# A change to a kernel

A Trainium2 kernel in raw Bass. Each change is traced through the code before it is run; then its result is given, and at the end why.

## The inputs

From the reference program:

~~~python
D_MODEL = 1024
BATCH = 1
SEQ = 256
DEPTH = 2
MIX_WIDTH = D_MODEL
RWKV_WIDTH = MIX_WIDTH // 2
HEAD_SIZE = 64
RWKV_HEADS = RWKV_WIDTH // HEAD_SIZE
DECAY_LORA = 64
AAA_LORA = 64
MV_LORA = 32
GATE_LORA = 128
RWKV_COLS = 3 * RWKV_WIDTH + DECAY_LORA + AAA_LORA + GATE_LORA
POOL_WIDTH = MIX_WIDTH - RWKV_WIDTH
POOL_WINDOWS = (2, 4, 8, 16)
POOL_GROUP = POOL_WIDTH // len(POOL_WINDOWS)
IN_COLS = RWKV_COLS + POOL_WIDTH
GN_EPS = 64e-5
NORM_EPS = 1e-6
N_KEYS = 128
N_EXPERTS = N_KEYS * N_KEYS
PEER_HEADS = 8
PEER_QDIM = 256
PEER_HALF = PEER_QDIM // 2
PEER_TOPK = 16
TOK_BLOCK = 128
N_A_LAYERS = DEPTH // 2
N_B_LAYERS = DEPTH - N_A_LAYERS
D_RNN = D_MODEL
LRU_HEADS = 4
LRU_BLOCK = D_RNN // LRU_HEADS
CONV_WIDTH = 4
LRU_C = 8.0
MLA_HEADS = 16
QK_NOPE = 64
QK_ROPE = 32
V_HEAD = 64
Q_LORA = 384
KV_LORA = 256
ROPE_THETA = 10000.0
Q_BLOCK = 128
ATTN_SCALE = 1.0 / math.sqrt(QK_NOPE + QK_ROPE)
N_EXPERTS_2 = N_KEYS * N_KEYS
PEER_HALF_2 = PEER_QDIM // 2
def setup_inputs(seed=0):
    out = dict(first_inputs(seed))
    for name, value in second_inputs(seed + 1).items():
        if name != "x":
            out[name + "_2"] = value
    return out
def setup_inputs(seed=0):
    import zlib
    import numpy as np
    out = dict(_drawn_inputs(seed))
    spreads = {}
    factors = {'ln1_g': 4.77,
     'w_up': 5.05,
     'a0': 3.014,
     'a_up': 3.254,
     'vres_down': 5.455,
     'vres_mu': 6.845,
     'vres_v0': 5.183,
     'vres_up': 5.301,
     'k_k': 43.416,
     'k_a': 4.692,
     'r_k': 3.383,
     'lnx_g': 23.485,
     'lnx_b': 21.514,
     'pool_scale': 5.471,
     'ln2_g': 3.833,
     'lnf_g': 3.636,
     'norm_mix_g_2': 2.712,
     'norm_ffn_g_2': 3.09,
     'lru_ba_2': 8.0,
     'lru_bx_2': 5.598,
     'kv_ada_b_2': 5.929,
     'kv_norm_g_2': 8.0,
     'mla_kv_latent_g_2': 7.328,
     'mla_q_latent_g_2': 8.0,
     'final_g_2': 7.761}
    for name, (base, spread) in spreads.items():
        noise = np.random.default_rng([zlib.crc32(name.encode()), seed]).standard_normal(out[name].shape)
        drawn = base * np.exp(spread * noise) if base else spread * noise
        out[name] = __import__('jax').numpy.asarray(drawn.astype(out[name].dtype))
    for name, factor in factors.items():
        out[name] = (out[name] * factor).astype(out[name].dtype)
    return out
~~~

## The kernel

This version passes the check below. Parts that the changes do not touch are left out, as marked.

~~~python
from contextlib import ExitStack, contextmanager
import numpy as np
import concourse.bass as bass
from concourse import mybir
F32 = mybir.dt.float32
F32R = mybir.dt.float32r
U32 = mybir.dt.uint32
I32 = mybir.dt.int32
ALU = mybir.AluOpType
ACT = mybir.ActivationFunctionType
AX = mybir.AxisListType
P = 128
T = 256
D = 1024
DC = D // P
# ... lines 16 to 20 left out
HEADS = 8
# ... lines 22 to 33 left out
SPL = 2
# ... lines 35 to 58 left out
SEGS = {}
# ... lines 60 to 72 left out
        for name, count in mix + [(f"q{l}", 16)]:
# ... lines 74 to 84 left out
TAKEN = {}
_e = 0
for _name in SEGS:
    TAKEN[_name] = _e
# ... lines 89 to 99 left out
FOLDS_BEFORE = [0, 0, 48, 96, 160]
# ... lines 101 to 103 left out
POOL_LOWERS = TT * STEPS // 2
ONES_AT = STEPS + PAIRS + 5
def by_pool(k):
    return k % 2 == 1 and k < TT * STEPS
SMALL = {"mix0": 64, "mix1": 128, "mix2": 144, "mix3": 176}
NORMS_BEFORE = {"out0": 1, "out1": 3, "lout": 6, "wo": 8}
HSPLIT = {"ffn0": 3, "ffn1": 6, "ffn2": 9, "ffn3": 13, "wo": 11}
EB = 4
# ... lines 112 to 117 stand in the diff
PRODUCTS = []
for _name in ("LT", "L", "L2T", "T1T", "T2T", "At", "Bt", "Kt", "Vt",
              "Z0", "X1", "XT1", "Z1", "X2", "XT2", "Gm", "Z2", "X3", "XT3", "Z3", "X4", "XT4", "Z4", "XT5",
              "XA", "U0", "RpT", "Q", "W", "Y"):
    PRODUCTS += [(_name, 0), (_name, 1)]
# ... lines 123 to 145 left out
class Seen:
    def __init__(self, eng, chain):
        self.eng, self.chain_sem, self.base, self.here = eng, chain, {}, None
    def __call__(self, sem, k=1):
# ... lines 150 to 152 left out
        else:
            i, per, got = self.here
            got[sem.name] = got.get(sem.name, 0) + k
            at = self.base.get(sem.name, 0) + got[sem.name]
            self.eng.wait_ge(sem, at if i is None else i * per[sem.name] + at)
# ... lines 158 to 162 left out
    def link(self, ins, sem=None):
        sem = sem or self.chain_sem
        ins.then_inc(sem, 1)
        self(sem)
# ... lines 167 to 176 left out
            self.base[s] = self.base.get(s, 0) + turns * k
def build(nc, x_in_dram, w_tiles, u_tiles, v_tiles, params, consts, lora, lru_w, mla_w, mla_uv, keys_t, pool_inv,
          positions, out):
    with ExitStack() as ctx:
        def sb(name, shape, dt=F32):
# ... lines 182 to 187 stand in the diff
        t_lo = sb("t_lo", [P, SPL, D], F32R)
# ... lines 189 to 194 stand in the diff
        mods = sb("mods", [P, 48])
        mod_kv = sb("mod_kv", [P, 16])
        gain = sb("gain", [P, DC])
        c_act = sb("c_act", [P, 2, DC])
        acc = sb("acc", [P, D])
# ... lines 200 to 202 left out
        ps = ctx.enter_context(nc.psum_tensor("ps", [P, 8, 512], F32))
        row_sums = lambda bank: ps[:, bank:bank + 3:2, 0:1].rearrange("p t one -> p (t one)")
        rinv_all = ps[:, 2, 0:T]
        ident, ones, head_ones, iota = (cst[:, k, :] for k in range(4))
        def pcol(name):
            a, n = PCOLS[name]
            return par[:, a:a + n]
        def carve(spec):
            at, got = 0, {}
# ... lines 212 to 238 left out
        wide = carve([("w", (DC, T))])["w"]
# ... lines 240 to 269 left out
        SC_SLOT = TK_SLOT - TT * 16 * P // T
        assert SC_SLOT > STEPS + PAIRS + 2 and TK_SLOT > LATE > SC_SLOT + 2 and (LATE + 1) % EB == 0 and KEYS - LATE == GROUPS + 1
        tk = carve([("w", (DC, T)), ("keys", (16, P)), ("q", (16, T)), ("gap", (SC_SLOT * T - 8192,)),
# ... lines 273 to 312 left out
        hi_done = sem("hi_done")
        lo_done = sem("lo_done")
# ... lines 315 to 317 left out
        tile_used = sem("tile_used")
        taken = sem("taken")
# ... lines 320 to 329 left out
        row_turned = sem("row_turned")
# ... lines 331 to 338 left out
        rinv_wide = sem("rinv_wide")
        lat_squares = sem("lat_squares")
        squares_added = sem("squares_added")
        lat_sums = sem("lat_sums")
        ms_ready = sem("ms_ready")
        root = sem("root")
# ... lines 345 to 350 stand in the diff
        lora_in = sem("lora_in")
        lora_mm = sem("lora_mm")
        dec_out = sem("dec_out")
        a_out = sem("a_out")
        gate_out = sem("gate_out")
        vres_mm = sem("vres_mm")
# ... lines 357 to 442 left out
        def _(sp):
# ... lines 444 to 450 left out
            for name, (first, count, source, s0) in SEGS.items():
                def load(n, j, k, i, name=name, source=source, s0=s0):
# ... lines 453 to 456 left out
                    else:
                        sp.wait_ge(lo_done, n - RAW + 1)
# ... lines 459 to 470 left out
                if name == "in0":
# ... lines 472 to 477 left out
                    for t in range(16):
                        if t < RAW:
                            sp.wait_ge(lo_done, count - RAW + t + 1)
# ... lines 481 to 493 left out
            for c in range(DC):
                sp.wait_ge(fin, c + 1)
                sp.dma_start(out[:, c, :], wide[:, c, :]).then_inc(out_done, 16)
            sp.wait_ge(out_done, 16 * DC)
        @block.gpsimd
        def _(pool):
# ... lines 500 to 508 left out
            def lower_halves(l):
                first = SEGS[f"u{l}"][0]
                for k in range(1, TT * STEPS, 2):
# ... lines 512 to 515 left out
                    pool.wait_ge(hi_done, j + 1)
                    pool.tensor_tensor(t_lo[:, j % SPL, :], raw[:, j % RAW, :], t_hi[:, j % SPL, :].bitcast(F32),
                                       ALU.subtract).then_inc(lo_by_pool, 1)
# ... lines 519 to 533 left out
            def moving_averages(l):
                zp, inv = rk["zp"], rk["inv"]
                pool.wait_ge(taken, TAKEN[f"in{l}"] + SEGS[f"in{l}"][1])
# ... lines 537 to 556 left out
                pool.tensor_tensor(rk["bonus"], rk["bonus"], rk["gate"], ALU.mult).then_inc(gate_bonus, 1)
            for l in range(4):
# ... lines 559 to 575 left out
                else:
                    pool.dma_start(ml["posi"].bitcast(I32), positions[0:1, :].broadcast_to([P, T])).then_inc(pos_in, 16)
# ... lines 578 to 581 left out
                    pool.dma_start(arena[:, a:a + 64 * P].rearrange("p (m k) -> p m k", k=P), mla_w).then_inc(small_in, 16)
                    pool.dma_start(ml["uv"], mla_uv).then_inc(small_in, 16)
                pool.wait_ge(h_split, DC * HSPLIT[f"ffn{l}"])
                pool.dma_start(tk["keys"], keys_t[l]).then_inc(keys_in, 16)
# ... lines 586 to 590 left out
        def _(act):
            seen = Seen(act, chains["act"])
            def upper(n, j, i, name):
                early = (FIRST if name == "in0" else FIRST + 16) // RAW
                turn = (j // RAW + 1 + early) if i is None else i + (j // RAW + 1 + early)
                act.wait_ge(loaded[j % RAW], turn * 16)
                if j >= SPL:
                    act.wait_ge(tile_used, n - SPL + 1)
                act.copy(t_hi[:, j % SPL, :], raw[:, j % RAW, :]).then_inc(hi_done, 1)
            def ahead(name):
                first = SEGS[name][0]
                upper(first, first, None, name)
# ... lines 603 to 617 stand in the diff
                    upper(n, j, i, name)
                    take_out(k, j % 2).then_inc(taken, 1)
                tiles_in_loops(act, first + 2, count - 2, step)
                for k in (count - 2, count - 1):
                    act.wait_ge(tile_used, first + k + 1)
                    take_out(k, (first + k) % 2).then_inc(taken, 1)
                    if then:
                        upper(first + k + 2, first + k + 2, None, then)
            def at(k):
                return bass.ds(k, 1) if not isinstance(k, int) else slice(k, k + 1)
            def square_of(c):
                act.activation(wide[:, c, :], x[:, c, :], ACT.Square).then_inc(squares, 1)
# ... lines 630 to 633 left out
            def norm(bank=2):
                seen(sumsq)
                act.activation(root_of_row, row_sums(bank), ACT.Sqrt, scale=1.0 / D, bias=eps[:, 0:1]).then_inc(root, 1)
            def modulate(shift):
                for c in range(DC):
                    seen(normed)
                    act.activation(h_hi[:, c, :], wide[:, c, :], ACT.Identity, bias=shift[:, c:c + 1]).then_inc(h_up, 1)
            def split_upper(ready):
                for c in range(DC):
                    seen(ready)
                    act.copy(h_hi[:, c, :], wide[:, c, :]).then_inc(h_up, 1)
            def rwkv(l):
# ... lines 646 to 650 left out
                def beside(p):
                    if p + s == 1:
                        act.wait_ge(taken, got + 1)
                        act.activation(rw[0:64, 12, :], rw[0:64, 12, :], ACT.Tanh).then_inc(lora_in, 1)
                    if p + s == 2:
                        act.wait_ge(taken, got + 2)
                        act.activation(rw[:, 13, :], rw[:, 13, :], ACT.Sigmoid).then_inc(lora_in, 1)
                    if 1 <= p <= 4:
                        g = p - 1
                        act.wait_ge(taken, got + s + p)
# ... lines 661 to 663 left out
                    if p == 3:
                        seen(lora_mm)
                        for g in range(G4):
                            ins = act.activation(rk["dec"][:, g, :], quarter(2, g), ACT.Sigmoid,
                                                 bias=pcol(f"w0{l}")[:, g:g + 1])
                        ins.then_inc(dec_out, 1)
                    elif p == 4:
                        for g in range(G4):
                            ins = act.activation(rk["a"][:, g, :], quarter(4, g), ACT.Sigmoid,
                                                 bias=pcol(f"a0{l}")[:, g:g + 1])
                        seen.link(ins, a_out)
                    elif p == 5:
                        for g in range(G4):
                            ins = act.activation(rk["kp"][:, g, :], rk["a"][:, g, :], ACT.Identity, bias=gain[:, g:g + 1],
                                                 scale=k_a[:, g:g + 1])
                        ins.then_inc(kp_in, 1)
                    elif p == 6:
                        if l:
                            seen(vres_mm)
                            for g in range(G4):
                                ins = act.activation(rk["R"][:, g, :], quarter(2, g), ACT.Sigmoid,
                                                     bias=pcol("vres_v0")[:, g:g + 1])
# ... lines 686 to 689 left out
                    elif p == 8:
                        seen(cum_ready)
                        act.activation(rk["Pc"], rk["A"], ACT.Exp, scale=-DECAY).then_inc(decays, 1)
# ... lines 693 to 695 left out
                    elif p == 10:
                        of = lambda b: b.rearrange("p g (c t) -> p (g c) t", t=CH)
                        act.wait_ge(decays, 3 * l + 2)
                        act.copy(of(rk["Pprev"])[:, :, 1:], of(rk["Pc"])[:, :, 0:CH - 1]).then_inc(decays, 1)
# ... lines 700 to 705 left out
                for k in range(count):
# ... lines 707 to 709 left out
                    act.wait_ge(tile_used, n + 1)
                    if 14 <= m < 18:
                        act.wait_ge(taken, got + k)
                        act.copy(rk["zp"][:, m - 14, 16:], ps[:, n % 2, 0:T]).then_inc(taken, 1)
# ... lines 714 to 720 left out
                act.copy(pairs(rk["bonus"]), ps[:, 2:4, :]).then_inc(bonus_out, 1)
# ... lines 722 to 725 left out
                for g in range(G4):
                    ins = act.activation(rk["bonus"][:, g, :], rk["bonus"][:, g, :], ACT.Identity,
                                         bias=pcol(f"lnx_b{l}")[:, g:g + 1])
# ... lines 729 to 732 left out
                for g in range(G4):
                    ins = act.activation(rk["gate"][:, g, :], rk["gate"][:, g, :], ACT.Identity,
                                         scale=pcol(f"lnx_g{l}")[:, g:g + 1])
                ins.then_inc(gate_gained, 1)
                seen(pool_mm)
                for g in range(G4):
                    act.activation(h_hi[:, 4 + g, :], pooled_sums(g), ACT.Identity,
                                   scale=pcol(f"pool_scale{l}")[:, g:g + 1]).then_inc(h_up, 1)
# ... lines 741 to 746 left out
                for c in range(G4):
                    seen(mix_ready)
                    act.copy(h_hi[:, c, :], wide[:, c, :]).then_inc(h_up, 1)
            def chunks(l):
                def out_of(name, k):
                    act.wait_ge(pe_blk, l * PAIR_STEPS + NTH[name, k] + 1)
                    act.copy(pair_at[k][name], pair_bank(NTH[name, k] % 8)).then_inc(blk_copied, 1)
# ... lines 754 to 756 left out
            def lru():
# ... lines 758 to 787 left out
                act.activation(sp[:, 1, :], sp[:, 1, :], ACT.Ln, bias=ones[:, 0:1]).then_inc(sp_b, 1)
                for k in range(count):
# ... lines 790 to 792 left out
                    act.wait_ge(tile_used, n + 1)
                    to = lr["rp"][:, k, 3:] if k < 8 else lr["gate"][:, k - 8, :]
                    act.copy(to, ps[:, n % 2, 0:T]).then_inc(taken, 1)
# ... lines 796 to 821 left out
                act.wait_ge(taken, got + 16)
                for c in range(DC):
                    act.activation(lr["gate"][:, c, :], lr["gate"][:, c, :], ACT.Gelu).then_inc(gelu_out, 1)
                ahead("lout")
                split_upper(mix_ready)
            def attention():
                pairs = lambda v, j: v[:, 2 * j:2 * j + 2, :].rearrange("p a t -> p (a t)")
                def take(to, bank):
                    seen(kv_mm)
                    act.copy(to, ps[:, bank, :]).then_inc(kv_out, 1)
# ... lines 832 to 841 left out
                def turned(h):
                    seen(pt_mm)
                    act.copy(ml["pT"][:, h % 2].rearrange("p a t -> p (a t)"), ps[:, 4 + h % 2, :]).then_inc(pt_out, 1)
                def attended(j):
                    seen(av_mm)
                    act.copy(h_hi[:, j, :], ps[:, 6, 0:T]).then_inc(av_up, 1)
# ... lines 848 to 851 left out
                for k in range(3):
                    if k == 0:
                        upper(first + 2, first + 2, None, "dq")
                    act.wait_ge(tile_used, first + k + 1)
                    act.copy(ml["cq"][:, k, :], ps[:, (first + k) % 2, 0:T]).then_inc(taken, 1)
# ... lines 857 to 886 left out
            def modulate_for(which, then):
                first = SEGS[then][0]
                if which == "mix0":
                    act.wait_ge(x_in, 16)
                    for c in range(DC):
                        square_of(c)
                    norm()
                    ahead(then)
                    modulate(mods[:, 0:8])
# ... lines 896 to 905 stand in the diff
                        squares_from(arena_free, 0)
                    else:
                        squares_from(x_new, DC * (0 if which == "mix1" else 2))
                    norm(4 if which == "mix2" else 2)
                    if which == "kv":
                        modulate(mod_kv[:, 0:8])
                    else:
                        modulate(mods[:, 0:8])
# ... lines 914 to 921 left out
            def weights(l, m):
                act.wait_ge(away_done, GROUPS * l + m + 1)
                for q in range(4):
                    t = 8 * m + 4 + q
                    ins = act.activation(hot_cols[m % 2][:, 4 + q, :], hot_cols[m % 2][:, 4 + q, :], ACT.Relu,
                                         bias=sel[:, 2, t:t + 1], scale=minus_w[:, 4 * m + q:4 * m + q + 1])
                ins.then_inc(weighted, 1)
            def tiles_and_hots(l):
# ... lines 930 to 932 left out
                for k in range(LATE, KEYS):
                    b = (first + k) % 2
                    if k + 2 < KEYS:
                        upper(first + k + 2, first + k + 2, None, name)
                    elif k + 2 == KEYS:
                        upper(below, below, None, f"v{l}")
                    else:
                        act.wait_ge(tile_used, first + k + 1)
                    act.activation(ps[:, b, 0:T], ps[:, b, 0:T], ACT.Gelu).then_inc(act_up, 1)
# ... lines 942 to 949 stand in the diff
                        act.copy(tk["sc"][:, tt, 4 * b:4 * b + 4, :].rearrange("p a k -> p (a k)"),
                                 ps[:, 2 + b, :]).then_inc(score_out, 1)
                name = f"u{l}"
                first = SEGS[name][0]
                def gelu(k):
                    act.wait_ge(taken, TAKEN[name] + k + 1)
                    act.activation(act_slot(k, None), act_slot(k, None), ACT.Gelu).then_inc(lifted, 1)
                for k in range(2, LATE + 2):
                    if k == SC_SLOT + 2:
                        seen(ranked)
                    act.wait_ge(tile_used, first + k - 1)
                    act.copy(act_slot(k - 2, None), by_quads(ps[:, (first + k) % 2, T:2 * T])).then_inc(copied, 1)
                    upper(first + k, first + k, None, name)
                    if k in (SOFT + 3, STEPS + SOFT + 3):
                        seen(sm_in)
                        act.activation(tk["e"][:, 2], tk["e"][:, 2], ACT.Exp).then_inc(sm_exp, 1)
# ... lines 966 to 978 left out
                def upper_gated(k, i, j):
                    act.copy(by_quads(wa_hi[:, j % 4, :]), act_slot(k, i)).then_inc(wah, 1)
# ... lines 981 to 987 left out
                act.wait_ge(tile_used, first + KEYS)
# ... lines 989 to 993 left out
            act.activation(c_act[:, 0, :], pcol("c0"), ACT.Silu).then_inc(c_ready, 1)
            act.activation(c_act[:, 1, :], pcol("c1"), ACT.Silu).then_inc(c_ready, 1)
            for l in range(4):
                if l == 3:
                    modulate_for("kv", "dkv")
                    attention()
                else:
                    modulate_for(f"mix{l}", ("in0", "in1", "lin")[l])
                    if l < 2:
                        rwkv(l)
# ... lines 1004 to 1010 stand in the diff
                    norm()
        @block.vector
        def _(dve):
            seen = Seen(dve, chains["dve"])
            link = seen.link
            tts, ts, stt, cp = dve.tensor_tensor, dve.tensor_scalar, dve.scalar_tensor_tensor, dve.tensor_copy
            def lower(n, j, name):
                dve.wait_ge(hi_done, n + 1)
                tts(t_lo[:, j % SPL, :], raw[:, j % RAW, :], t_hi[:, j % SPL, :].bitcast(F32),
                    ALU.subtract).then_inc(lo_done, 1)
            def ahead(name):
                first = SEGS[name][0]
                lower(first, first, name)
                lower(first + 1, first + 1, name)
            def lowers(name):
                first, count = SEGS[name][:2]
# ... lines 1027 to 1034 stand in the diff
                    dve.wait_ge(squares, DC * NORMS_BEFORE[name] + c + 1)
                    return tts(wide[:, 0, :], wide[:, 0, :], wide[:, c, :], ALU.add)
                for k in range(2, count):
                    lower(first + k, first + k, name)
# ... lines 1039 to 1052 stand in the diff
                if a >= 48:
                    return tts(mod_kv[:, a - 48:b - 48], ps[:, bank, a:b], pcol("kv_ada_b")[:, a - 48:b - 48], ALU.add)
                return tts(mods[:, a:b], ps[:, bank, a:b], bias[:, a:b], ALU.add)
            def modulation(l, groups, bank, turned):
                dve.wait_ge(row_turned, TURNED[l - 1] + turned)
                link(add_bias(l, groups, bank), mod_ready)
# ... lines 1059 to 1100 left out
            def fold_late(l, g, kc, i):
                at = FOLDS_BEFORE[l] * 8 + 64 * g + 16 * (kc // 2 + 1)
                dve.wait_ge(ada_in[kc % 2], at if i is None else i * 64 + at)
# ... lines 1104 to 1112 left out
            def inverse_root():
                seen(root)
                dve.reciprocal(rinv_of_row, root_of_row).then_inc(rinv_rows, 1)
            def scaled_by(to, g, c, done):
                stt(to[:, c, :], x[:, c, :], g[:, c:c + 1], rinv_all, ALU.mult, ALU.mult).then_inc(done, 1)
            def modulated(shift):
                def lower_of(c):
                    seen(h_up)
                    stt(h_lo[:, c, :], wide[:, c, :], shift[:, c:c + 1], h_hi[:, c, :].bitcast(F32), ALU.add, ALU.subtract)\
                        .then_inc(h_split, 1)
                for c in range(DC):
                    scaled_by(wide, gain, c, normed)
                    if c >= 2:
# ... lines 1126 to 1137 stand in the diff
                    dve.wait_ge(row_turned, TURNED[0] + 3)
                    link(add_bias(1, [2], 5))
                if then != "dq":
                    inverse_root()
                    seen(rinv_wide)
                modulated(shift)
                if then == "in1":
                    dve.wait_ge(row_turned, TURNED[0] + 4)
                    link(add_bias(1, [3], 5))
                if then != "dq":
                    lower(first + 1, first + 1, then)
            def split_lower():
                for c in range(DC):
                    seen(h_up)
                    tts(h_lo[:, c, :], wide[:, c, :], h_hi[:, c, :].bitcast(F32), ALU.subtract).then_inc(h_split, 1)
            def rwkv(l):
# ... lines 1154 to 1165 left out
                ts(gain[:, 0:4], pcol(f"k_a{l}"), -1.0, 1.0, ALU.mult, ALU.add).then_inc(omu_ready, 1)
# ... lines 1167 to 1171 left out
                def beside(p):
# ... lines 1173 to 1178 left out
                    elif p == 6:
                        seen(kp_in)
                        dve.wait_ge(taken, TAKEN[name] + s + 4)
                        link(tts(kp, kp, k_in, ALU.mult))
                    elif p == 7:
                        dve.wait_ge(taken, TAKEN[name] + s + 6)
                        reach(0)
                        reach(1)
                    elif p == 8:
                        dve.wait_ge(taken, TAKEN[name] + s + 8)
                        reach(2)
                        reach(3).then_inc(bonus_in, 1)
                    elif p == 9:
# ... lines 1192 to 1194 left out
                        cp(spread(rk["y"]), hn[:, 2, :].unsqueeze(2).broadcast_to([P, 2 * HEADS, CH])).then_inc(kk_inv, 1)
# ... lines 1196 to 1206 left out
                    elif p == 14:
                        tts(rk["B"], rk["B"], Pinv, ALU.mult)
                        if l:
                            seen(vres_out)
                            dve.wait_ge(taken, TAKEN[name] + s + 12)
# ... lines 1212 to 1217 left out
                for k in range(count):
# ... lines 1219 to 1223 left out
                    if not 14 <= m < 18:
                        m = min(m, 14)
                        seen(zm_done)
                        stt(rw[:, m, 1:], ps[:, n % 2, 0:T - 1], mu[:, m:m + 1], rw[:, m, 1:], ALU.mult, ALU.add)\
                            .then_inc(taken, 1)
# ... lines 1229 to 1231 left out
                dve.wait_ge(taken, TAKEN[name] + count)
# ... lines 1233 to 1288 left out
                def read_out(k):
                    cp(chunks_of(rk["y"], k), pair_bank(NTH["Y", k] % 8)).then_inc(state_out, 1)
# ... lines 1291 to 1306 left out
                for b in range(2):
                    seen(mean_mm)
                    stt(y[:, b], ps[:, 2 + b, :], -1.0 / 64, y[:, b], ALU.mult, ALU.add).then_inc(centred, 1)
                def pooled_lower(b):
                    seen(h_up, 2)
                    for g in (2 * b, 2 * b + 1):
                        stt(h_lo[:, 4 + g, :], pooled_sums(g), pcol(f"pool_scale{l}")[:, g:g + 1],
                            h_hi[:, 4 + g, :].bitcast(F32), ALU.mult, ALU.subtract).then_inc(h_split, 1)
                pooled_lower(0)
                seen(gate_gained)
                for b in range(2):
                    seen(var_in)
                    tts(y[:, b], y[:, b], halves(rk["gate"])[:, b], ALU.mult)
                seen(var_root)
                link(dve.reciprocal(hn[:, 2, :], hn[:, 1, :]))
                cp(spread(d1), hn[:, 2, :].unsqueeze(2).broadcast_to([P, 2 * HEADS, CH])).then_inc(var_inv, 1)
# ... lines 1323 to 1325 left out
                for b in range(2):
                    link(tts(y[:, b], y[:, b], ps[:, 2 + b, :], ALU.mult))
                    for g in (2 * b, 2 * b + 1):
                        tts(wide[:, g, :], rk["y"][:, g, :], rk["bonus"][:, g, :], ALU.add).then_inc(mix_ready, 1)
                for c in range(G4):
                    seen(h_up)
                    tts(h_lo[:, c, :], wide[:, c, :], h_hi[:, c, :].bitcast(F32), ALU.subtract).then_inc(h_split, 1)
                if l == 0:
                    dve.wait_ge(row_turned, 6)
                    add_bias(0, [4, 5], 6)
                else:
                    modulation(1, [4, 5], 6, 6)
            def lru():
                rp, xc, ig, tau, sp = (lr[n] for n in ("rp", "xc", "ig", "tau", "sp"))
                first, count = SEGS["lin"][:2]
                got = TAKEN["lin"]
                w = lambda k, c: pcol("conv_w")[:, 8 * k + c:8 * k + c + 1]
                def conv(c):
                    dve.wait_ge(taken, got + c + 1)
                    link(ts(xc[:, c, :], rp[:, c, 0:T], w(0, c), pcol("conv_b")[:, c:c + 1], ALU.mult, ALU.add))
                    for k in range(1, 4):
                        ins = stt(xc[:, c, :], rp[:, c, k:k + T], w(k, c), xc[:, c, :], ALU.mult, ALU.add)
# ... lines 1348 to 1350 left out
                def one_less(half):
# ... lines 1352 to 1354 left out
                    stt(tau[:, some, :], lr["sq"][:, some, :], 1.0, tau[:, some, :], ALU.add, ALU.mult).then_inc(beta_in, 1)
# ... lines 1356 to 1366 left out
                tts(sp[:, 0, :], sp[:, 0, :], pcol("lam"), ALU.max).then_inc(sp_a, 1)
# ... lines 1368 to 1391 left out
                for c in range(DC):
                    seen(gelu_out)
                    tts(wide[:, c, :], lr["gate"][:, c, :], lr["hs"][:, c, :], ALU.mult).then_inc(mix_ready, 1)
                modulation(2, [2, 3, 4, 5], 4, 6)
                split_lower()
            def attention():
# ... lines 1398 to 1435 left out
                dve.wait_ge(taken, TAKEN["dkv"] + 4)
# ... lines 1437 to 1442 left out
                dve.wait_ge(taken, TAKEN["dq"] + 3)
# ... lines 1444 to 1586 left out
            def gates(l):
# ... lines 1588 to 1599 left out
                def activated(k):
# ... lines 1601 to 1603 left out
                    tts(act_slot(k, None), by_quads(ps[:, b, 0:T]), act_slot(k, None), ALU.mult).then_inc(taken, 1)
                def gate(m):
                    dve.wait_ge(gates_t, GROUPS * l + m + 1)
                    dve.wait_ge(taken, TAKEN[name] + LATE + m + 1)
# ... lines 1608 to 1635 left out
            def experts_out(l):
# ... lines 1637 to 1639 left out
                def lower_gated(k, s, i, j):
                    dve.wait_ge(wah, k + (1 + KEYS * l))
                    tts(by_quads(wa_lo[:, j % 4, :]), act_slot(s, i), by_quads(wa_hi[:, j % 4, :].bitcast(F32)),
                        ALU.subtract).then_inc(wal, 1)
# ... lines 1644 to 1679 left out
                dve.wait_ge(tile_used, first + KEYS)
# ... lines 1681 to 1693 left out
            for l in range(4):
                if l == 3:
                    norm(pcol("kv_g"), mod_kv[:, 8:16], mod_kv[:, 0:8], "dkv")
                    attention()
                else:
                    if l == 0:
                        first_norm()
                    elif l == 1:
                        norm(pcol("mix_g1"), mods[:, 8:16], mods[:, 0:8], "in1")
                    else:
                        norm(pcol("mix_g2"), mods[:, 8:16], mods[:, 0:8], "lin")
                    if l < 2:
# ... lines 1706 to 1714 stand in the diff
                if l == 1:
                    inverse_root()
                    seen(rinv_wide)
                    for c in range(DC):
                        scaled_by(x, pcol("lnf_g"), c, arena_free)
                    seen(arena_free, DC)
                elif l == 3:
                    inverse_root()
                    seen(rinv_wide)
                    for c in range(DC):
                        scaled_by(wide, pcol("final_g"), c, fin)
        @block.tensor
        def _(pe):
            seen = Seen(pe, None)
            mm = pe.matmul
            def products(name, a=0, b=None, fresh=False, chunks=range(DC), midway=None):
                first, count = SEGS[name][:2]
                def step(n, j, k, i, fresh=False):
                    pe.wait_ge(lo_done if fresh else hi_done, n + 1)
                    if not (TAKEN[name] == 0 and i is None and k < 2):
                        pe.wait_ge(taken, k + (TAKEN[name] - 1))
                    o = ps[:, j % 2, 0:T]
                    hi = t_hi[:, j % SPL, :].rearrange("p (c m) -> p c m", c=DC)
                    lo = t_lo[:, j % SPL, :].rearrange("p (c m) -> p c m", c=DC)
                    for m, c in enumerate(chunks):
                        if fresh:
                            if midway and m == 2:
                                midway()
                            seen(h_split)
                        mm(o, hi[:, c, :], h_hi[:, c, :], start=(m == 0), stop=False)
                        mm(o, hi[:, c, :], h_lo[:, c, :], start=False, stop=False)
                        if fresh:
                            ins = mm(o, lo[:, c, :], h_hi[:, c, :], start=False, stop=(m == DC - 1))
                    if not fresh:
                        pe.wait_ge(lo_done, n + 1)
                        for c in range(DC):
                            ins = mm(o, lo[:, c, :], h_hi[:, c, :], start=False, stop=(c == DC - 1))
                    ins.then_inc(tile_used, 1)
                if fresh and TAKEN[name] == 0:
                    step(first, first, 0, None, True)
                    step(first + 1, first + 1, 1, None)
                    a = 2
                elif fresh:
                    step(first, first, 0, None, True)
                    a = 1
                in_loops(pe, name, a, b or count, step)
            def merged(l, a, b):
                name, first = f"u{l}", SEGS[f"u{l}"][0]
                def step(n, j, k, i):
                    pe.wait_ge(hi_done, n + 1)
                    pe.wait_ge(taken, k + (TAKEN[name] - 1))
                    hi = t_hi[:, j % SPL, :].rearrange("p (c m) -> p c m", c=DC)
                    lo = t_lo[:, j % SPL, :].rearrange("p (c m) -> p c m", c=DC)
# ... lines 1768 to 1770 left out
                    if by_pool(j - first):
                        at = POOL_LOWERS * l + (j - first) // 2 + 1
                        pe.wait_ge(lo_by_pool, at if i is None else i * 2 + at)
                    else:
                        pe.wait_ge(lo_done, n + 1)
                    for c in range(DC):
                        ins = mm(ps[:, j % 2, 0:T], lo[:, c, :], h_hi[:, c, :], start=False, stop=(c == DC - 1))
                    ins.then_inc(tile_used, 1)
# ... lines 1779 to 1794 left out
            def spread_rows():
                seen(rinv_rows)
                for tt in range(TT):
                    ins = pe.transpose(ps[:, 2, tt * P:(tt + 1) * P], rinv_of_row[:, tt:tt + 1].broadcast_to([P, P]), ident)
                ins.then_inc(rinv_wide, 1)
            def keep_clock(n, bank):
                for _ in range(n):
                    mm(ps[:, bank, 0:T], ident, cst[:, 0:2, :].rearrange("p a k -> p (a k)"), start=True, stop=True)
            def squares_of_out(name):
                seen(squares_added)
                for c in (0, 6, 7):
                    if c:
                        pe.wait_ge(squares, DC * NORMS_BEFORE[name] + c + 1)
                    for tt in range(TT):
                        ins = mm(ps[:, 2 + 2 * tt, 0:1], wide[:, c, tt * P:(tt + 1) * P], ones[:, 0:1], start=(c == 0),
                                 stop=(c == DC - 1))
                seen.skip(squares, DC)
                ins.then_inc(sumsq, 1)
# ... lines 1813 to 1823 left out
            def by_token(src, bank, ready=None):
                for g in range(G4):
                    if ready and g % 2 == 0:
                        seen(ready)
                    for tt in range(TT):
                        at = tt * HEADS + 2 * g
# ... lines 1830 to 2015 left out
            def attention():
# ... lines 2017 to 2058 left out
                def attend(j):
                    pe.wait_ge(pt_out, 2 * j + 2)
                    if j:
                        pe.wait_ge(h_split, DC * HSPLIT["wo"] + j)
# ... lines 2063 to 2094 left out
                for j in range(AH // 2):
                    if j + 1 < AH // 2:
                        scores(j + 1)
                    if j in (0, 2, 4):
                        queries_up(2 * (j // 2 + 1), 7, (9, 14, 15)[j // 2])
                    if j >= 1:
                        attend(j - 1)
                    turn_weights(2 * j)
# ... lines 2103 to 2110 stand in the diff
                    for b in range(4):
                        if tt:
                            seen(score_out)
                        for k in range(4):
                            hp = 4 * b + k
                            ins = mm(ps[:, 2 + b, k * P:(k + 1) * P], tk["q"][:, hp, tt * P:(tt + 1) * P],
                                     tk["keys"][:, hp, :], start=True, stop=True)
# ... lines 2118 to 2129 left out
                def gate(m):
# ... lines 2131 to 2146 left out
                def step(n, j, k, i):
                    pe.wait_ge(hi_done, n + 1)
# ... lines 2149 to 2158 left out
                    pe.wait_ge(lo_done, n + 1)
# ... lines 2160 to 2162 left out
                    ins.then_inc(tile_used, 1)
# ... lines 2164 to 2189 left out
            for l in range(4):
# ... lines 2191 to 2204 left out
                    lru()
                else:
                    attention()
                name = ("out0", "out1", "lout", "wo")[l]
                if l < 2:
# ... lines 2210 to 2220 stand in the diff
                    spread_rows()
def _by_chunk(a, n):
    a = np.asarray(a)
    return np.moveaxis(a.reshape(*a.shape[:-1], n, P), -1, 0)
def _tiles(w, pad=0):
# ... lines 2226 to 2340 left out
~~~

## The check

Each version is built for the chip and then run in the instruction-level simulator with its race detector on. The run must end, and the outputs must be finite and agree with the reference within bounds. A version can fail by a data race, a semaphore race, a deadlock, NaN or inf, wrong values, a read of memory that it has not written, or a refusal by the build. The simulator fills memory that was never written with NaN and refuses most reads of bytes that still belong to an earlier tile.

## Change 1, to the kernel above

~~~diff
--- before.py
+++ after.py
@@ -112,6 +112,8 @@
 POOL_FROM, POOL_TO = 2, 4
 GATE_BANKS = [4, 6]
 GROUPS = T // 8
+TQ = T + 4
+GAINED_AT = 18176
 LRU_BANKS = [2, 4, 6, 2]
 POOL_BANK = 4
 NCONST = 14
@@ -182,6 +184,9 @@
             return ctx.enter_context(nc.sbuf_tensor(name, shape, dt))
         def sem(name):
             return ctx.enter_context(nc.semaphore(name))
+        with nc.sbuf_tensor("below_gained", [P, GAINED_AT], F32), \
+                nc.sbuf_tensor("gained", [P, 2, DC, TQ], F32R) as gained:
+            pass
         arena = sb("arena", [P, KEYS * T])
         raw = sb("raw", [P, RAW, D])
         t_hi = sb("t_hi", [P, SPL, D], F32R)
@@ -189,6 +194,9 @@
         x = sb("x", [P, DC, T])
         h_both = sb("h_both", [P, DC, 2, T], F32R)
         h_hi, h_lo = h_both[:, :, 0, :], h_both[:, :, 1, :]
+        g_hi, g_lo = gained[:, 0], gained[:, 1]
+        q_bias = arena[:, GAINED_AT + 2 * DC * TQ:GAINED_AT + 2 * DC * TQ + 16]
+        q_rinv = arena[:, GAINED_AT + 2 * DC * TQ + 16:GAINED_AT + 2 * DC * TQ + 16 + T]
         mark = sb("mark", [P, 1])
         par = sb("par", [P, NPAR])
         cst = sb("cst", [P, 4, P])
@@ -345,6 +353,9 @@
         normed = sem("normed")
         h_up = sem("h_up")
         h_split = sem("h_split")
+        g_up = sem("g_up")
+        g_split = sem("g_split")
+        q_scaled = sem("q_scaled")
         arena_free = sem("arena_free")
         omu_ready = sem("omu_ready")
         zm_done = sem("zm_done")
@@ -603,15 +614,20 @@
                 upper(first + 1, first + 1, None, name)
             def uppers_and_squares(name, then):
                 first, count = SEGS[name][:2]
+                def gained_and_square(c):
+                    act.wait_ge(taken, TAKEN[name] + c + 1)
+                    if c == 0:
+                        act.activation(g_hi[:, :, T:T + 2], mods[:, 24:32].unsqueeze(2).broadcast_to([P, DC, 2]), ACT.Identity)
+                    act.activation(g_hi[:, c, 0:T], x[:, c, :], ACT.Identity, scale=gain[:, c:c + 1]).then_inc(g_up, 1)
+                    square_of(c)
                 for k in range(2, count):
                     upper(first + k, first + k, None, name)
                     if k >= 3:
-                        act.wait_ge(taken, TAKEN[name] + k - 2)
-                        square_of(k - 3)
+                        gained_and_square(k - 3)
                 upper(first + count, first + count, None, then)
                 for c in range(count - 3, count):
-                    act.wait_ge(taken, TAKEN[name] + c + 1)
-                    square_of(c)
+                    gained_and_square(c)
+                upper(first + count + 1, first + count + 1, None, then)
             def project(name, take_out, then=None):
                 first, count = SEGS[name][:2]
                 def step(n, j, k, i):
@@ -896,10 +912,6 @@
                 elif which == "mix3":
                     ahead(then)
                     modulate(mods[:, 0:8])
-                elif which.startswith("ffn"):
-                    norm()
-                    upper(first + 1, first + 1, None, then)
-                    modulate(mods[:, 24:32])
                 else:
                     ahead(then)
                     if which == "mix2":
@@ -942,8 +954,23 @@
                     if k - LATE + 1 < GROUPS:
                         distances(l, k - LATE + 1)
                         weights(l, k - LATE + 1)
+            def queries(l):
+                name = f"q{l}"
+                first, count = SEGS[name][:2]
+                for k in range(count):
+                    n, b = first + k, (first + k) % 2
+                    if k + 2 < count:
+                        upper(n + 2, n + 2, None, name)
+                    if k == 0:
+                        norm()
+                    seen(q_scaled)
+                    act.activation(tk["q"][:, k, :], ps[:, b, 0:T], ACT.Identity, bias=q_bias[:, k:k + 1]).then_inc(taken, 1)
+                    if k < DC:
+                        seen(normed)
+                        act.activation(h_hi[:, k, :], wide[:, k, :], ACT.Identity, bias=mods[:, 24 + k:25 + k]).then_inc(h_up, 1)
+                    if k + 2 >= count:
+                        upper(n + 2, n + 2, None, f"u{l}")
             def peer(l):
-                project(f"q{l}", lambda k, b: act.copy(tk["q"][:, at(k), :], ps[:, b:b + 1, 0:T]), f"u{l}")
                 for tt in range(TT):
                     for b in range(4):
                         seen(score_mm)
@@ -1004,7 +1031,7 @@
                     else:
                         lru()
                 uppers_and_squares(("out0", "out1", "lout", "wo")[l], f"q{l}")
-                modulate_for(f"ffn{l}", f"q{l}")
+                queries(l)
                 peer(l)
                 if l % 2:
                     squares_from(x_new, DC * l)
@@ -1027,8 +1054,15 @@
                 tiles_in_loops(dve, first + 2, count - 2, lambda n, j, k, i: lower(n, j, name))
             def at(k):
                 return bass.ds(k, 1) if not isinstance(k, int) else slice(k, k + 1)
-            def add_products(name, gate, then):
+            def add_products(name, gate, g, then):
                 first, count = SEGS[name][:2]
+                link(stt(gain[:, :], mods[:, 32:40], 1.0, g, ALU.add, ALU.mult))
+                def gained_lower(c):
+                    seen(g_up)
+                    if c == 0:
+                        tts(g_lo[:, :, T:T + 2], mods[:, 24:32].unsqueeze(2).broadcast_to([P, DC, 2]), g_hi[:, :, T:T + 2].bitcast(F32), ALU.subtract)
+                    stt(g_lo[:, c, 0:T], x[:, c, :], gain[:, c:c + 1], g_hi[:, c, 0:T].bitcast(F32), ALU.mult,
+                        ALU.subtract).then_inc(g_split, 1)
                 def take_out(k, b):
                     return stt(x[:, k, :], ps[:, b, 0:T], gate[:, k:k + 1], x[:, k, :], ALU.mult, ALU.add)
                 def add_square(c):
@@ -1039,14 +1073,42 @@
                     take_out(k - 2, (first + k) % 2).then_inc(taken, 1)
                     if k >= 5:
                         link(add_square(k - 4))
+                    if k >= 3:
+                        gained_lower(k - 3)
                 for k in (count - 2, count - 1):
                     dve.wait_ge(tile_used, first + k + 1)
                     take_out(k, (first + k) % 2).then_inc(taken, 1)
                     if k == count - 2:
                         lower(first + count, first + count, then)
+                        gained_lower(k - 1)
                         link(add_square(4))
                         add_square(5).then_inc(squares_added, 1)
-                dve.wait_ge(taken, TAKEN[name] + count)
+                gained_lower(count - 2)
+                gained_lower(count - 1)
+                lower(first + count + 1, first + count + 1, then)
+            def queries(l):
+                name = f"q{l}"
+                first, count = SEGS[name][:2]
+                def lower_of(c):
+                    seen(h_up)
+                    stt(h_lo[:, c, :], wide[:, c, :], mods[:, 24 + c:25 + c], h_hi[:, c, :].bitcast(F32), ALU.add,
+                        ALU.subtract).then_inc(h_split, 1)
+                for k in range(count):
+                    n, b = first + k, (first + k) % 2
+                    if k == 0:
+                        lower(n + 2, n + 2, name)
+                        inverse_root()
+                        seen(rinv_wide)
+                        link(cp(q_rinv, rinv_all))
+                    dve.wait_ge(tile_used, n + 1)
+                    cp(q_bias[:, k:k + 1], ps[:, b, T:T + 1])
+                    tts(ps[:, b, 0:T], ps[:, b, 0:T], q_rinv, ALU.mult).then_inc(q_scaled, 1)
+                    if k and k + 2 < count:
+                        lower(n + 2, n + 2, name)
+                    if k < DC:
+                        scaled_by(wide, gain, k, normed)
+                    if 1 <= k <= DC:
+                        lower_of(k - 1)
             def add_bias(l, groups, bank):
                 bias = pcol(f"ada_b{l}")
                 a, b = 8 * groups[0], 8 * groups[-1] + 8
@@ -1126,12 +1188,12 @@
                         lower_of(c - 2)
                 lower_of(DC - 2)
                 lower_of(DC - 1)
-            def norm(g, scale, shift, then, begun=False):
+            def norm(g, scale, shift, then):
                 first = SEGS[then][0]
                 if then == "dq":
                     ahead(then)
                     modulation(3, [0, 1], 5, IN_NORM[3])
-                elif not begun:
+                else:
                     lower(first, first, then)
                 link(stt(gain[:, :], scale, 1.0, g, ALU.add, ALU.mult))
                 if then == "in1":
@@ -1706,9 +1768,8 @@
                         rwkv(l)
                     else:
                         lru()
-                add_products(("out0", "out1", "lout", "wo")[l], mods[:, 16:24], f"q{l}")
-                norm(pcol(f"ffn_g{l}"), mods[:, 32:40], mods[:, 24:32], f"q{l}", begun=True)
-                lowers(f"q{l}")
+                add_products(("out0", "out1", "lout", "wo")[l], mods[:, 16:24], pcol(f"ffn_g{l}"), f"q{l}")
+                queries(l)
                 choose(l)
                 gates(l)
                 experts_out(l)
@@ -2103,8 +2164,35 @@
                     turn_weights(2 * j + 1)
                 late_sums(3, 6, 8, 7)
                 attend(AH // 2 - 1)
-            def peer(l):
-                products(f"q{l}", fresh=True)
+            def queries(l, out_name):
+                name = f"q{l}"
+                first, count = SEGS[name][:2]
+                for k in range(count):
+                    n = j = first + k
+                    pe.wait_ge(hi_done if k else lo_done, n + 1)
+                    pe.wait_ge(taken, k + (TAKEN[name] - 1))
+                    o = ps[:, j % 2, 0:T + 2]
+                    hi = t_hi[:, j % SPL, :].rearrange("p (c m) -> p c m", c=DC)
+                    lo = t_lo[:, j % SPL, :].rearrange("p (c m) -> p c m", c=DC)
+                    for c in range(DC):
+                        if k == 0:
+                            seen(g_split)
+                        mm(o, hi[:, c, :], g_hi[:, c, 0:T + 2], start=(c == 0), stop=False)
+                        mm(o, hi[:, c, :], g_lo[:, c, 0:T + 2], start=False, stop=False)
+                        if k == 0:
+                            ins = mm(o, lo[:, c, :], g_hi[:, c, 0:T + 2], start=False, stop=(c == DC - 1))
+                    if k:
+                        if k == 1:
+                            spread_rows()
+                        pe.wait_ge(lo_done, n + 1)
+                        for c in range(DC):
+                            ins = mm(o, lo[:, c, :], g_hi[:, c, 0:T + 2], start=False, stop=(c == DC - 1))
+                    ins.then_inc(tile_used, 1)
+                    if k == 0:
+                        squares_of_out(out_name)
+                seen(h_split, DC)
+            def peer(l, out_name):
+                queries(l, out_name)
                 pe.wait_ge(keys_in, 16 * (l + 1))
                 pe.wait_ge(taken, TAKEN[f"q{l}"] + 16)
                 for tt in range(TT):
@@ -2210,11 +2298,7 @@
                     products(name, fresh=True, chunks=(4, 5, 6, 7, 0, 1, 2, 3), midway=lambda: return_and_sums(l))
                 else:
                     products(name, fresh=True)
-                squares_of_out(name)
-                keep_clock(1, 7)
-                spread_rows()
-                keep_clock(3, 7)
-                peer(l)
+                peer(l, name)
                 if l % 2:
                     for c in range(DC):
                         row_squares(c)
~~~

### Trace

1. Diff hunks in order.
   - Constants: `TQ` = 260, `GAINED_AT` = 18176.
   - `gained` is allocated above a spacer and freed before `arena`, so it aliases arena floats 18176 to 22336. `q_bias` follows to 22352 and `q_rinv` to 22608.
   - Semaphores `g_up`, `g_split`, `q_scaled` are new.
   - ACT `uppers_and_squares` also writes `g_hi` and raises tile q1. The ffn branch of `modulate_for` goes. ACT `queries` is new: banks 0/1, `tk["q"]`, `h_hi`.
   - DVE `add_products` now forms `gain` at its start and writes `g_lo`. DVE `queries` is new. The `begun` path of `norm` goes.
   - PE `queries` replaces `products(q, fresh=True)`. `squares_of_out` and `spread_rows` move inside it, and `keep_clock` goes.

2. Space and alias. The stack of two temporary tensors adds nothing once freed. The arena is `KEYS * T` = 32768 floats and the last new index is 22608, so all is in bounds. `g_hi` spans 0 to 258 of 260 columns; the columns 258 and 259 are never read.

3. Who else uses floats 18176 to 22608? `tk["q"]` ends at 8192 and `tk["sc"]` may overlap. ACT writes `sc` only after `seen(score_mm)`, and PE scores only after `pe.wait_ge(taken, TAKEN[f"q{l}"] + 16)`, so all query products and evacuations are over. The earlier rk, lr and ml carvings are left out; the first `g_hi` write waits on `taken` for the first out tile, whose products waited on every `h_split`. Remaining overlaps there cannot be judged from the printed lines.

4. `add_products` loop, count 8. DVE k=2 takes out tile 0; k=3 takes out 1, then `gained_lower(0)`; k=7 gives 4 in sequence. In the tail k=6 gives 5, then 6 and 7 follow: eight in all. ACT does `gained_and_square(k - 3)` for k=3..7, then 5, 6, 7: also eight. At k=3 ACT raises tile 3 (needs `tile_used` for tile 1), then waits `taken` 1, given by DVE at k=2. No cycle there. For q0, ACT raises at `first + count` after tile 6 is used; DVE lowers it before needing `g_up` 6. It moves forward.

5. Are x and `g_hi` ordered for `gained_lower`? `seen(g_up)` follows ACT's read of x[c], itself after `taken`. The shift columns are written by ACT just before the c=0 activation that increments `g_up`, in a strict FIFO, so one wait covers both.

6. The first DVE instruction of `add_products` is now `link(stt(gain[:, :], mods[:, 32:40], 1.0, g, ALU.add, ALU.mult))`. Who wrote `mods[:, 32:40]`? For l=1, `modulation(1, [4, 5], 6, 6)` ends in `link(add_bias(...), mod_ready)`, whose link both increments and waits. For l=2, `modulation(2, [2, 3, 4, 5], 4, 6)` links too. For l=3 the writer's line is left out.

7. For l=0 the last lines of `rwkv` are `dve.wait_ge(row_turned, 6)` and `add_bias(0, [4, 5], 6)`. With groups 4 and 5, a = 32 and b = 48, so `add_bias` returns `tts(mods[:, 32:48], ...)`. Its result gets no `then_inc` and no `link`. The printed line numbers are continuous from there to `def lru`, so nothing follows in `rwkv`. The main loop then calls `add_products` directly.

8. Does anything stand between that write and the `stt`? Within `add_products` the new `link(stt(...))` comes right after the `SEGS` lookup, which emits nothing. `link` waits after its own instruction, not before it. So two consecutive DVE instructions write and read the same 8 columns with no semaphore. The Trainium skill's VectorE page states that the pipeline drain does not make a same-engine read-after-write safe, and that a semaphore or an intervening DVE op is what removes the stale read.

9. Was it safe before? Formerly the same `stt` sat in `norm` after the whole of `add_products`, with its `hi_done` and `tile_used` waits, links of `add_square` and the wait `dve.wait_ge(taken, TAKEN[name] + count)` on DVE's own later increments. The unlinked `add_bias` was covered by that; the move removes the cover. Here `row_turned` orders only PE's bank 6 writes with the `add_bias` read, not its output.

10. Queries, first trips. PE k=0 waits `lo_done` and each `g_split`, writes bank 0 or 1 columns 0 to 258 (within 512), then `squares_of_out`. ACT k=0 raises tile n+2 after tile n is used, then `norm` waits `sumsq`. DVE lowers n+2, then `inverse_root`, and waits `rinv_wide`. PE k=1 does its upper products, then `spread_rows`. No circle: DVE needs no tile 1 before `rinv_wide`.

11. Middle and last trips. DVE lowers n+2 for k=0 and for 1..13: tiles 2 to 15, complete. ACT raises 2 to 15, then u0 and u1. `lower_of(k - 1)` for k=1..8 gives `h_split` 8, matched by `seen(h_split, DC)` on PE. `cp(q_bias...)` precedes the `tts` that increments `q_scaled`, on one FIFO queue, so ACT sees both. PE reuses a bank only after `taken`, which ACT gives after its read.

12. Values. The product of W with x·gain is scaled by `q_rinv`, and column T holds W times the shift, added as a bias after scaling. The algebra equals the old modulated query. `wide` is rewritten by `scaled_by` only after `rinv_wide`, which follows `sumsq`, so PE's reads of the squares are over.

13. Weighing. The schedules of step 10 and 11 hold, and the sums agree. The fault of steps 7 and 8 stands on every schedule in layer 0, before any query tile: DVE reads `mods[:, 32:40]` with nothing ordering it after the DVE write. The forecast is that the race detector stops on this read-after-write pair.

Verdict before the run: it fails with a data race (chance of passing: 12 in 100).

### Result

The version failed with a data race.

~~~text
RaceCondition: Single-core race (core 0)
READ(mods) without proper synchronization with prior op WRITE(mods) which is DVE instruction #202, but this READ is only synchronized with DVE instructions through #197.
Prior Instruction I-9220 : DVE TensorTensor wait:S[row_turned]>=6 out=[dt.float32@mods_set+32:[[48, 128], [1, 16]]] in=[dt.float32@ps_set+3104:[[4096, 128], [1, 16]], dt.float32@par_set+48:[[481, 128], [1, 16]]] op=AluOpType.add 
Current Instruction I-9221 : DVE TensorScalarPtr out=[dt.float32@gain_set:[[8, 128], [1, 8]]] in=[dt.float32@mods_set+32:[[48, 128], [1, 8]], 1, dt.float32@par_set+72:[[481, 128], [1, 8]]] op0=AluOpType.add reverse0=False op1=AluOpType.mult reverse1=False apply_transpose=False is_tensor_scalar_addr=False is_scalar_tensor_tensor=True is_tensor_tensor_scan=False negate_second_output=False  update:S[chain_dve]++1
~~~

## Trying a fix

Steps 7 and 8 found it. The WRITE, I-9220 (DVE #202), is `add_bias(0, [4, 5], 6)`: mods+32, 16 columns. The READ, I-9221, is the new `gain` instruction, covered only through #197. The write must signal completion and DVE must wait before reading.

~~~diff
--- before.py
+++ after.py
@@ -1395,5 +1395,5 @@
                 if l == 0:
                     dve.wait_ge(row_turned, 6)
-                    add_bias(0, [4, 5], 6)
+                    link(add_bias(0, [4, 5], 6))
                 else:
                     modulation(1, [4, 5], 6, 6)
~~~

`link` puts an increment of the DVE chain on the write of `mods[:, 32:48]` and waits for it, so the `gain` read follows a completed write. The count stays consistent because `Seen` tracks it, and no other engine must act for the wait to end. Layers 1 and 2 already link. What remains is layer 3's left-out writer and a possible race in the aliased `gained` range, which this first stop may have hidden. Chance of passing: 82 in 100.

The patched version passed the check.

The run confirms that the linked write closes the race and that neither layer 3's left-out writer nor the aliased `gained` range stopped the check; the patched version was not run on a chip. The patch cures the fault and keeps the whole change. The other printed `add_bias` calls are already inside a `link`.

## Why change 1 failed

The deciding rule is on the Trainium skill's VectorE page: the drain after a DVE instruction does not make a same-engine read-after-write safe. Before the change, the wait on `taken` for DVE's own later increments and the `link(add_square(...))` calls stood between write and read. The page reports stale reads measured on trn2 between consecutive DVE instructions, so a chip could take a stale scale into layer 0's gain (not run).

The trace in hindsight. The forecast was right, and by the true cause. Steps 7 and 8 decided it, and both hold. Step 9 correctly named what had protected the read.

Recounted: 18176 + 4160 = 22336, then 22352 and 22608; columns 32 to 47 written; eight `gained_lower` calls; lowers for tiles 2 to 15.

Step 3 left the earlier arena carvings open and step 6 the layer 3 writer of `mods`, both in left-out lines. The patched version changes only the `add_bias` line, so the simulator accepts both, as it does the waits of steps 5, 10 and 11. That settles nothing for the chip.

To carry over. When an instruction is moved earlier on the same VectorE queue, find the last writer of each operand on that engine and check that a wait that proves the completion of that writer, or of a later compute instruction of the same engine, directly or through another engine's wait, or an explicit drain, stands before the read; queue order alone is not enough. A helper called without its linking wrapper may have been covered only by waits that the move leaves behind it.
